# A change to a kernel

A Trainium2 kernel in Tile. Each change is traced through the code before it is run; then its result is given, and at the end why.

## The inputs

From the reference program:

~~~python
D_MODEL = 1024
BATCH = 1
SEQ = 1024
DEPTH = 2
N_META = 16
EPS = 1e-6
SSD_D_INNER = 2 * D_MODEL
SSD_HEAD_DIM = 64
SSD_HEADS = SSD_D_INNER // SSD_HEAD_DIM
SSD_GROUPS = 8
SSD_HPG = SSD_HEADS // SSD_GROUPS
SSD_STATE = 128
SSD_CONV = 4
SSD_CHUNK = 128
SSD_CONV_DIM = SSD_D_INNER + 2 * SSD_GROUPS * SSD_STATE
SSD_IN_DIM = SSD_D_INNER + SSD_CONV_DIM + SSD_HEADS
MLA_HEADS = 16
MLA_NOPE = 64
MLA_ROPE = 32
MLA_V = 64
MLA_QK = MLA_NOPE + MLA_ROPE
MLA_Q_RANK = 384
MLA_KV_RANK = 256
MLA_IN_DIM = MLA_Q_RANK + MLA_KV_RANK + MLA_ROPE
ROPE_THETA = 10000.0
ATTN_BLOCK = 128
D_FF = 4 * D_MODEL
N_SSD_LAYERS = (DEPTH + 1) // 2
N_MLA_LAYERS = DEPTH // 2
kernel_name = "hybrid_ssd_mla_meta_trunk"
_drawn_inputs = setup_inputs
def setup_inputs(seed: int = 0) -> dict:
    key = jax.random.key(seed)
    ks = jax.random.split(key, 24)
    f32 = jnp.float32
    def nrm(k, shape, fan_in):
        return jax.random.normal(k, shape, f32) * (fan_in ** -0.5)
    def gain(k, shape):
        return 1.0 + 0.02 * jax.random.normal(k, shape, f32)
    ns, nm = N_SSD_LAYERS, N_MLA_LAYERS
    dt0 = jnp.exp(jax.random.uniform(ks[7], (ns, SSD_HEADS), f32, np.log(1e-3), np.log(1e-1)))
    return {
        "x": jax.random.normal(ks[0], (BATCH, SEQ, D_MODEL), f32),
        "meta_tokens": jax.random.normal(ks[1], (N_META, D_MODEL), f32),
        "ln_mix": gain(ks[2], (DEPTH, D_MODEL)),
        "ln_mlp": gain(ks[3], (DEPTH, D_MODEL)),
        "ssd_w_in": nrm(ks[4], (ns, D_MODEL, SSD_IN_DIM), D_MODEL),
        "ssd_conv_w": nrm(ks[5], (ns, SSD_CONV, SSD_CONV_DIM), SSD_CONV),
        "ssd_conv_b": 0.02 * jax.random.normal(ks[6], (ns, SSD_CONV_DIM), f32),
        "ssd_dt_bias": dt0 + jnp.log(-jnp.expm1(-dt0)),
        "ssd_a_log": jnp.log(jax.random.uniform(ks[8], (ns, SSD_HEADS), f32, 1.0, 16.0)),
        "ssd_d": 1.0 + 0.1 * jax.random.normal(ks[9], (ns, SSD_HEADS), f32),
        "ssd_norm": gain(ks[10], (ns, SSD_D_INNER)),
        "ssd_w_out": nrm(ks[11], (ns, SSD_D_INNER, D_MODEL), SSD_D_INNER),
        "mla_w_in": nrm(ks[12], (nm, D_MODEL, MLA_IN_DIM), D_MODEL),
        "mla_q_a_norm": gain(ks[13], (nm, MLA_Q_RANK)),
        "mla_w_q_b": nrm(ks[14], (nm, MLA_Q_RANK, MLA_HEADS * MLA_QK), MLA_Q_RANK),
        "mla_kv_a_norm": gain(ks[15], (nm, MLA_KV_RANK)),
        "mla_w_kv_b": nrm(ks[16], (nm, MLA_KV_RANK, MLA_HEADS * (MLA_NOPE + MLA_V)), MLA_KV_RANK),
        "mla_q_norm": gain(ks[17], (nm, MLA_QK)),
        "mla_k_norm": gain(ks[18], (nm, MLA_QK)),
        "mla_w_out": nrm(ks[19], (nm, MLA_HEADS * MLA_V, D_MODEL), MLA_HEADS * MLA_V),
        "mlp_w_up": nrm(ks[20], (DEPTH, D_MODEL, D_FF), D_MODEL),
        "mlp_w_down": nrm(ks[21], (DEPTH, D_FF, D_MODEL), D_FF),
    }
def setup_inputs(seed=0):
    import zlib
    import numpy as np
    out = dict(_drawn_inputs(seed))
    spreads = {}
    factors = {'ln_mlp': 2.932,
     'ssd_norm': 3.664,
     'mla_q_a_norm': 8.0,
     'mla_kv_a_norm': 8.0,
     'mla_q_norm': 8.0,
     'mla_k_norm': 8.0}
    for name, (base, spread) in spreads.items():
        noise = np.random.default_rng([zlib.crc32(name.encode()), seed]).standard_normal(out[name].shape)
        drawn = base * np.exp(spread * noise) if base else spread * noise
        out[name] = __import__('jax').numpy.asarray(drawn.astype(out[name].dtype))
    for name, factor in factors.items():
        out[name] = (out[name] * factor).astype(out[name].dtype)
    return out
~~~

## The kernel

This version passes the check below. Parts that the changes do not touch are left out, as marked.

~~~python
import numpy as np
from contextlib import ExitStack
import concourse.bass as bass
import concourse.tile as tile
from concourse import mybir
from concourse.masks import make_identity
from concourse._compat import with_exitstack
F32 = mybir.dt.float32
F32R = mybir.dt.float32r
BF16 = mybir.dt.bfloat16
AF = mybir.ActivationFunctionType
ALU = mybir.AluOpType
AX = mybir.AxisListType
PSUM = bass.MemoryType.PSUM
DRAM = bass.MemoryType.DRAM
P = 128
D = 1024
KD = D // P
SEQ = 1024
META = 16
T = SEQ + META
# ... lines 22 to 27 stand in the diff
HPG = 4
HEADS = 32
CONVD = 4096
DFF = 4096
AH = 16
NOPE, ROPE, VD, QK = 64, 32, 64, 96
QR, KVR = 384, 256
NEG = -1.0e30
@with_exitstack
def trunk(ctx: ExitStack, tc, x, meta, ln_mix, ln_mlp, w_in, conv_w, conv_b, dt_bias, a_log, d_skip,
          ssd_norm, w_out, m_in, q_a_g, w_qb, kv_a_g, w_kvb, q_g, k_g, m_out, w_up, w_down,
          rope, out, dbg=None):
    nc = tc.nc
    V, S, G, PE = nc.vector, nc.scalar, nc.gpsimd, nc.tensor
    const = ctx.enter_context(tc.tile_pool(reuse_waits="tile", name="const", bufs=1))
    dram = ctx.enter_context(tc.tile_pool(reuse_waits="tile", name="dram", bufs=1, space=DRAM))
    right = ExitStack()
    actp = right.enter_context(tc.tile_pool(reuse_waits="tile", name="acts", bufs=1, side="right"))
    hn = actp.tile([P, KD, 2, T], F32R, name="hn")
    def x_rows(i):
        return meta if i == 0 else x[0, (i - 1) * P:i * P, :]
    xin_stack = ExitStack()
    xin = xin_stack.enter_context(tc.tile_pool(reuse_waits="tile", name="xin", bufs=4, side="right"))
    def x_load(i):
        xt = xin.tile([P, D], F32, name="xt")
        nc.sync.dma_start(xt[:CHUNKS[i][1], :], x_rows(i))
        return xt
    x_tiles = [x_load(i) for i in range(2)]
    g0 = xin.tile([P, D], F32, name="g0", bufs=1)
    nc.sync.dma_start(g0, ln_mix[0].partition_broadcast(P))
    x_tiles += [x_load(i) for i in range(2, 4)]
    ident = const.tile([P, P], F32, name="ident")
    make_identity(nc, ident)
    ones = const.tile([P, P], F32, name="ones")
    V.memset(ones, 1.0)
    tri = const.tile([P, P], F32, name="tri")
    G.affine_select(out=tri, in_=ones, compare_op=ALU.is_ge, fill=0.0, base=0,
                    pattern=[[1, P]], channel_multiplier=-1)
    mhalf = const.tile([P, 32], F32, name="mhalf")
    V.memset(mhalf, -0.5)
# ... lines 68 to 70 left out
    with tc.tile_pool(reuse_waits="tile", name="prows", bufs=1) as pr, \
            tc.tile_pool(reuse_waits="tile", name="prps", bufs=1, space=PSUM) as prps:
        rows = pr.tile([P, P], F32, name="rows")
        V.memset(rows, 0.0)
        for r0, src in ((R_MIX, ln_mix.rearrange("d (k p) -> (d k) p", p=P)),
# ... lines 76 to 80 left out
            nc.sync.dma_start(rows[r0:r0 + src.shape[0], :], src)
# ... lines 82 to 84 left out
        PE.transpose(tpp[:, 0, :], rows, ident)
        PE.transpose(tpp[:, 1, :], crow, ident)
        V.tensor_copy(prm, tpp[:, 0, :])
        V.tensor_scalar(cw, tpp[:, 1, :], 0.5, None, ALU.mult)
        V.tensor_scalar(prm[:, R_CB:R_CB + 32], prm[:, R_CB:R_CB + 32], 0.5, None, ALU.mult)
    def split_into(hi, lo, src, eng_hi, eng_lo):
        if eng_hi is S:
            S.copy(hi, src)
        else:
            eng_hi.tensor_copy(hi, src)
        eng_lo.tensor_tensor(lo, src, hi.bitcast(F32), ALU.subtract)
    def mm3(ps, pairs):
        n = len(pairs)
        for i, (whi, wlo, xhi, xlo) in enumerate(pairs):
            PE.matmul(ps, whi, xhi, start=i == 0, stop=False)
            PE.matmul(ps, whi, xlo, start=False, stop=False)
# ... lines 101 to 107 stand in the diff
        kt, m = src.shape[0] // P, src.shape[1]
        n = kt * m
        raw = wraw_pool.tile([P, WE], F32, name="wraw")
        nc.sync.dma_start(raw[:, :n].rearrange("p (k m) -> p k m", k=kt), src.rearrange("(k p) m -> p k m", p=P))
        hl = whl_pool.tile([P, 2, WE], F32R, name="whl")
        split_into(hl[:, 0, :n], hl[:, 1, :n], raw[:, :n], S, G)
        return [hl[:, i, :n].rearrange("p (k m) -> p k m", k=kt) for i in range(2)]
    def gain_split(h, row0, acts, sq_sum, pool, pieces):
        for k in range(KD):
            gn = prm[:, row0 + k:row0 + k + 1]
            for t0, n in pieces:
                ts = slice(t0, t0 + n)
                S.activation(acts[k][:, 0, ts], h[:, k, ts], AF.Copy, scale=gn)
                V.scalar_tensor_tensor(acts[k][:, 1, ts], h[:, k, ts], gn, acts[k][:, 0, ts].bitcast(F32),
                                       ALU.mult, ALU.subtract)
            for i, (t0, n) in enumerate(pieces):
                ts = slice(t0, t0 + n)
                if k == 0:
                    S.activation(sq_sum[:, ts], h[:, k, ts], AF.Square)
                else:
                    sq = pool.tile([P, 512], F32, name="sqk")[:, :n]
                    S.activation(sq, h[:, k, ts], AF.Square)
                    (V if k == KD - 1 or i == 0 else G).tensor_tensor(sq_sum[:, ts], sq_sum[:, ts], sq, ALU.add)
# ... lines 131 to 136 left out
    ssd = ExitStack()
    psm = ssd.enter_context(tc.tile_pool(reuse_waits="tile", name="psm", bufs=3, space=PSUM))
    psa = ssd.enter_context(tc.tile_pool(reuse_waits="tile", name="psa", bufs=2, space=PSUM))
    sp = ssd.enter_context(tc.tile_pool(reuse_waits="tile", name="sp", bufs=1))
    spb = ssd.enter_context(tc.tile_pool(reuse_waits="tile", name="spb", bufs=2))
    def proj_part(w, m, t0, n, evac):
        ps = psm.tile([P, 512], F32, name="psm")
# ... lines 144 to 148 left out
        for t0, n in THIRDS:
            proj_part(w, m, t0, n, evac)
    def x_chunk(i):
        c0, n = CHUNKS[i]
# ... lines 153 to 155 left out
        junk = xin.tile([P, D], F32, name="junk", bufs=1)
# ... lines 157 to 213 left out
    with tc.tile_pool(reuse_waits="tile", name="dtp", bufs=1) as dp:
# ... lines 215 to 231 left out
        done = 0
        for t0, n in THIRDS:
            if t0 == 0:
                for i in range(3):
                    x_chunk(i)
                done = 3
# ... lines 238 to 246 left out
        S.activation(e, e, AF.Exp, scale=-1.0)
# ... lines 248 to 269 left out
        for src, dst in ((v, dtk), (acs, ack)):
            ps = psa.tile([P, 9, HEADS], F32, name="tp")
# ... lines 272 to 283 left out
    spa = ssd.enter_context(tc.tile_pool(reuse_waits="tile", name="spa", bufs=2))
    def ssd_core(g, xT, bT, cT, zs):
        h0 = HPG * g
        gsq = spa.tile([P, T], F32, name="gsq")
        st = None
        for c, (c0, n) in enumerate(CHUNKS):
# ... lines 290 to 293 left out
            tp = psa.tile([P, 512], F32, name="tp")
# ... lines 295 to 341 left out
            sq = spa.tile([P, 2, P], F32, name="sq")
# ... lines 343 to 346 left out
        for t0, n in THIRDS:
            ps = psm.tile([P, 512], F32, name="psm")
            PE.matmul(ps[0:1, :n], ones[:, 0:1], gsq[:, t0:t0 + n], start=True, stop=True)
            S.copy(srow[:, t0:t0 + n], ps[0:1, :n])
# ... lines 351 to 353 left out
        V.tensor_scalar(gr, gr, 1.0 / 256.0, 4.0 * EPS, ALU.mult, ALU.add)
        G.tensor_tensor(gr, gr, mhalf[:TR, :TC], ALU.pow)
# ... lines 356 to 358 left out
    for g in range(GROUPS - 1):
        core = ssd_core(g, *cur)
        done = [0, 0]
        def between():
            done[0] += 1
            while done[1] * 6 < done[0] * 10:
                done[1] += 1
                next(core, None)
        cur = (*in_proj_bcx(g + 1, between), in_proj_z(g + 1, spa, between))
    right.close()
    right = ExitStack()
    hres = right.enter_context(tc.tile_pool(reuse_waits="tile", name="hres", bufs=1, side="right"))
    h = hres.tile([P, KD, T], F32, name="h")
    def out_cols(psp, name, acts, wsrc, m0, mn, pieces, first=False):
        whi, wlo = load_w(wsrc)
        for m in range(mn):
            ms = slice(m * P, (m + 1) * P)
            for t0, n in pieces:
                ts = slice(t0, t0 + n)
                ps = psp.tile([P, 512], F32, name=name)
                mm3(ps[:, :n], [(whi[:, k, ms], wlo[:, k, ms], a[:, 0, ts], a[:, 1, ts]) for k, a in enumerate(acts)])
                if first:
# ... lines 381 to 386 stand in the diff
        rb = spa.tile([P, T], F32, name="gsq")
        nc.sync.dma_start(rb, grs_d[g, :].partition_broadcast(P))
        raw = spa.tile([P, 2, T], F32, name="zs") if g % 2 == 0 else spb.tile([P, 2, T], F32, name="xT")
        nc.sync.dma_start(raw, gscr[g * 256:(g + 1) * 256, :].rearrange("(j p) t -> p j t", p=P))
        acts = []
        for j in range(2):
            k = 2 * g + j
            a = oap.tile([P, 2, T], F32R, name="oact")
            for t0, n in THIRDS:
                ts = slice(t0, t0 + n)
                V.scalar_tensor_tensor(raw[:, j, ts], raw[:, j, ts], prm[:, R_SN + k:R_SN + k + 1], rb[:, ts],
                                       ALU.mult, ALU.mult)
                split_into(a[:, 0, ts], a[:, 1, ts], raw[:, j, ts], S, G)
            acts.append(a)
# ... lines 401 to 407 stand in the diff
            xt = spb.tile([P, 3 + T], F32, name="pre")[:, :D]
            nc.sync.dma_start(xt[:n, :], x_rows(i))
            for b in range(2):
                ps = psm.tile([P, 4, P], F32, name="psm")
                for j in range(4):
                    PE.transpose(ps[:, j, :n], xt[:n, (4 * b + j) * P:(4 * b + j + 1) * P], ident[:n, :n])
                hs = h[:, 4 * b:4 * b + 4, c0:c0 + n]
                V.tensor_tensor(hs, hs, ps[:, :, :n], ALU.add)
            yield
    acts0 = ssd_acts(0)
    core = ssd_core(GROUPS - 1, *cur)
    outs = ssd_out(0, acts0, True)
    acts = ssd_acts(1)
    for i, _ in enumerate(core):
        if i in (1, 3):
            next(outs)
        if i == 4:
            outs = ssd_out(1, acts)
        if i in (5, 7):
            next(outs)
    res = residual()
    for g in range(2, GROUPS):
        for _ in ssd_out(g, ssd_acts(g)):
            next(res, None)
    for _ in res:
        pass
    ssd.close()
    oap_stack.close()
    if dbg == "ssd":
        for k in range(KD):
            nc.sync.dma_start(out[0, :, :].rearrange("t (k p) -> p k t", p=P)[:, k, :], h[:, k, META:])
        right.close()
        return
    def mlp(h, layer, pieces, tail=None):
        FC = 256
        with ExitStack() as st:
            ap_ = st.enter_context(tc.tile_pool(reuse_waits="tile", name="mact", bufs=KD))
            xs = [ap_.tile([P, 2, T], F32R, name="mx") for _ in range(KD)]
            one = st.enter_context(tc.tile_pool(reuse_waits="tile", name="mone", bufs=1))
            rb = one.tile([P, T], F32, name="rb")
            tp = st.enter_context(tc.tile_pool(reuse_waits="tile", name="mtmp", bufs=4))
            hp = st.enter_context(tc.tile_pool(reuse_waits="tile", name="mhid", bufs=4))
            pd = st.enter_context(tc.tile_pool(reuse_waits="tile", name="mpd", bufs=4, space=PSUM))
            pu = st.enter_context(tc.tile_pool(reuse_waits="tile", name="mpu", bufs=4, space=PSUM))
# ... lines 452 to 468 left out
            def up(c):
                hid = []
                for m in range(FC // P):
# ... lines 472 to 482 left out
                    hid.append(a)
                return hid
            def down(c, hid, order):
                for m0 in (0, 4):
                    whi, wlo = load_w(w_down[layer, c * FC:(c + 1) * FC, m0 * P:(m0 + 4) * P])
                    for m, (t0, n) in order:
                        ms = slice(m * P, (m + 1) * P)
                        ts = slice(t0, t0 + n)
# ... lines 491 to 493 left out
                        V.tensor_tensor(h[:, m0 + m, ts], h[:, m0 + m, ts], ps[:, :n], ALU.add)
# ... lines 495 to 497 left out
            for c in range(nch):
                cur = up(c)
                if prev is not None:
                    down(c - 1, prev, order)
                prev = cur
            if tail is None:
                down(nch - 1, prev, order)
            else:
                tail(lambda p: down(nch - 1, prev, [(m, p) for m in range(KD)]), pieces)
    mlp(h, 0, THIRDS)
    if dbg == "mlp0":
        for k in range(KD):
            nc.sync.dma_start(out[0, :, :].rearrange("t (k p) -> p k t", p=P)[:, k, :], h[:, k, META:])
        right.close()
        return
    oscr = dram.tile([D, T], F32, name="oscr")
    hspill2 = dram.tile([P, KD, T], F32, name="hspill2")
    sums_d = dram.tile([AH, SEQ], F32, name="sums_d")
    rec_d = dram.tile([AH, SEQ], F32, name="rec_d")
    NQ = SEQ // P
# ... lines 518 to 524 stand in the diff
    tabs = lat_stack.enter_context(tc.tile_pool(reuse_waits="tile", name="tabs", bufs=1))
    cos2 = tabs.tile([P, 9, ROPE], F32, name="cos2")
    sin2 = tabs.tile([P, 9, ROPE], F32, name="sin2")
    qg = tabs.tile([P, QK], F32, name="qg")
    kg = tabs.tile([P, QK], F32, name="kg")
    idb = cst.tile([P, P], BF16, name="idb")
    maskb = cst.tile([P, 2 * P], BF16, name="maskb")
    maskq = cst.tile([P, P], F32, name="maskq")
    V.tensor_copy(idb, ident)
    nc.sync.dma_start(qg, q_g.partition_broadcast(P).rearrange("p o d -> p (o d)"))
    nc.sync.dma_start(kg, k_g.partition_broadcast(P).rearrange("p o d -> p (o d)"))
    gcol = cst.tile([QK, 2], F32, name="gcol")
    V.memset(gcol, 1.0)
    nc.sync.dma_start(gcol[:NOPE, 0:1], q_g.rearrange("o d -> d o")[:NOPE, :])
    nc.sync.dma_start(gcol[:NOPE, 1:2], k_g.rearrange("o d -> d o")[:NOPE, :])
# ... lines 540 to 561 stand in the diff
        V.tensor_copy(maskb[:, P:], mk)
        G.affine_select(out=maskq, in_=ng, compare_op=ALU.is_gt, fill=0.0, base=0,
                        pattern=[[1, P]], channel_multiplier=-1)
    with ExitStack() as st:
        sm = st.enter_context(tc.tile_pool(reuse_waits="tile", name="asm", bufs=1))
        sqp = st.enter_context(tc.tile_pool(reuse_waits="tile", name="asq", bufs=3))
        pt = st.enter_context(tc.tile_pool(reuse_waits="tile", name="apt", bufs=1, space=PSUM))
        pp = st.enter_context(tc.tile_pool(reuse_waits="tile", name="aps", bufs=4, space=PSUM))
        hsq = sm.tile([P, T], F32, name="hsq")
        sq = [sm.tile([P, T], F32, name=f"asq{i}") for i in range(2)]
        kpT = sm.tile([ROPE, T], F32, name="kpT")
        ap_ = st.enter_context(tc.tile_pool(reuse_waits="tile", name="aact", bufs=KD))
        xs = [ap_.tile([P, 2, T], F32R, name="ax") for _ in range(KD)]
        gain_split(h, R_MIX + KD, xs, hsq, sqp, THIRDS)
# ... lines 576 to 582 stand in the diff
        for m in range(6):
            mw = P if m < 5 else ROPE
            whi, wlo = load_w(m_in[0, :, m * P:m * P + mw])
            for t0, n in THIRDS:
                ts = slice(t0, t0 + n)
                ps = pp.tile([P, 512], F32, name="aps")
                mm3(ps[:mw, :n], [(whi[:, k, :], wlo[:, k, :], xs[k][:, 0, ts], xs[k][:, 1, ts])
                                  for k in range(KD)])
                if m == 5:
                    V.tensor_copy(kpT[:, ts], ps[:ROPE, :n])
                    continue
                if m in (0, 3):
                    S.activation(sq[m // 3][:, ts], ps[:, :n], AF.Square)
                else:
                    sqt = sqp.tile([P, 512], F32, name="sqk")[:, :n]
                    S.activation(sqt, ps[:, :n], AF.Square)
                    G.tensor_tensor(sq[m // 3][:, ts], sq[m // 3][:, ts], sqt, ALU.add)
                dst = qlat[m] if m < 3 else kvlat[m - 3]
                gn = prm[:, R_QA + m:R_QA + m + 1]
                S.activation(dst[:, 0, ts], ps[:, :n], AF.Copy, scale=gn)
# ... lines 603 to 627 stand in the diff
            k2 = sm.tile([P, 9, ROPE], F32, name=f"k2{w_}")[pr_, cs_, :]
            V.tensor_tensor(kr, pe[pr_, cs_, :], bc(rh, nn, ROPE), ALU.mult)
            V.tensor_tensor(k2, kr, kr, ALU.mult)
            V.tensor_reduce(sp_, k2, AX.X, ALU.add)
            V.tensor_scalar(sp_, sp_, 1.0 / QK, EPS, ALU.mult, ALU.add)
            V.tensor_tensor(ek[pr_, cs_], sp_, msk, ALU.mult)
            V.tensor_tensor(kr, kr, kg[pr_, NOPE:].unsqueeze(1).to_broadcast([nn, w_, ROPE]), ALU.mult)
            V.tensor_tensor(kpe[pr_, cs_, :], kr, cos2[pr_, cs_, :], ALU.mult)
            V.tensor_tensor(k2[:, :, 0:hd], kr[:, :, hd:], sin2[pr_, cs_, 0:hd], ALU.mult)
            V.tensor_tensor(k2[:, :, hd:], kr[:, :, 0:hd], sin2[pr_, cs_, hd:], ALU.mult)
# ... lines 638 to 643 stand in the diff
    qTl = [hb.tile([P, SEQ], F32R, name=f"qTl{i}") for i in range(NB)]
    kTh = [hb.tile([P, T], F32R, name=f"kTh{i}") for i in range(NB)]
    kTl = [hb.tile([P, T], F32R, name=f"kTl{i}") for i in range(NB)]
    NV, VW = 3, VD + 2
    vh = [hb.tile([P, 9, 2, VW], F32R, name=f"vh{i}") for i in range(NV)]
    vl = [hb.tile([P, 9, 2, VD], F32R, name=f"vl{i}") for i in range(NV)]
    for i in range(NB):
        G.memset(kTh[i][QK:QK + 1, :].bitcast(F32), 1.0)
    for i in range(NV):
        G.memset(vh[i][:, :, :, VD:].bitcast(F32), 1.0)
    sml = att.enter_context(tc.tile_pool(reuse_waits="tile", name="asml", bufs=2))
    ptl = att.enter_context(tc.tile_pool(reuse_waits="tile", name="aptl", bufs=3))
    fin = att.enter_context(tc.tile_pool(reuse_waits="tile", name="afin", bufs=2))
    pst = att.enter_context(tc.tile_pool(reuse_waits="tile", name="pst", bufs=2, space=PSUM))
    ppv = att.enter_context(tc.tile_pool(reuse_waits="tile", name="ppv", bufs=1, space=PSUM))
    ppj = att.enter_context(tc.tile_pool(reuse_waits="tile", name="ppj", bufs=5, space=PSUM))
    kq_tiles = {}
    def proj_tok(ps, lat, w, c0, n):
        k_n = len(lat)
        for i in range(k_n):
            xh, xl = lat[i][:, 0, c0:c0 + n], lat[i][:, 1, c0:c0 + n]
            PE.matmul(ps, xh, w[0][:, i, :], start=i == 0, stop=False)
            PE.matmul(ps, xh, w[1][:, i, :], start=False, stop=False)
            PE.matmul(ps, xl, w[0][:, i, :], start=False, stop=i == k_n - 1)
    def prep_kv(p):
        wkv = load_w(w_kvb[0, :, p * 256:(p + 1) * 256])
# ... lines 670 to 682 stand in the diff
            S.copy(kt[:n, cs_, :, :NOPE], ps[:n, :w_, :, :NOPE])
            for i, c in enumerate(grp):
                vdh, vdl = vhp[:n, c, :, :VD], vlp[:n, c, :, :]
# ... lines 686 to 693 stand in the diff
            G.tensor_tensor(kq, kq, mhalf[pr_, 0:2 * w_].rearrange("p (c j) -> p c j", j=2), ALU.pow)
# ... lines 695 to 751 stand in the diff
            np_ = -(-nk // 512)
            step = 2 * (-(-nk // (2 * np_)))
            mx = sml.tile([P, 4], F32, name="mx", bufs=4)
            for b in range(np_):
                k0 = b * step
                n = min(step, nk - k0)
                ps = ppj.tile([P, 512], F32, name="ppj")
                last = b == np_ - 1
# ... lines 760 to 801 stand in the diff
                S.activation(pf[:n, :w_], ps[:n, :w_], AF.Exp, scale=float(QK) ** -0.5)
                (S.copy if c % 2 else V.tensor_copy)(ph[:n, :w_], pf[:n, :w_])
# ... lines 804 to 810 stand in the diff
        rc = fin.tile([P, NQ], F32, name="rc")
        nc.sync.dma_start(rc, sums_d[hh, :].rearrange("(p i) -> p i", i=NQ))
        V.reciprocal(rc, rc)
# ... lines 814 to 862 stand in the diff
        return
    mlp(h, 1, HALVES)
    with tc.tile_pool(reuse_waits="tile", name="oo", bufs=3) as oo, tc.tile_pool(name="opt", bufs=4, space=PSUM) as opt:
        for c in range(NQ):
            ot = oo.tile([P, D], F32, name="ot")
            for b in range(2):
                ps = opt.tile([P, 4, P], F32, name="otp")
                for i in range(4):
                    PE.transpose(ps[:, i, :], h[:, 4 * b + i, META + c * P:META + (c + 1) * P], ident)
                if b:
                    S.copy(ot[:, 512:], ps.rearrange("p i q -> p (i q)"))
                else:
                    V.tensor_copy(ot[:, :512], ps.rearrange("p i q -> p (i q)"))
            nc.sync.dma_start(out[0, c * P:(c + 1) * P, :], ot)
# ... lines 877 to 879 left out
def rope_table():
    inv = (1.0 / (10000.0 ** (np.arange(0, ROPE, 2, dtype=np.float32) / np.float32(ROPE)))).astype(np.float32)
# ... lines 882 to 884 left out
def kernel(**inputs):
# ... lines 886 to 890 left out
    host["rope"] = rope_table()
    for name, a in host.items():
        arrays[f"in_{name}_dram"] = a
        args.append(nc.dram_tensor(f"in_{name}_dram", a.shape, mybir.dt.from_np(a.dtype), kind="ExternalInput").ap())
    args.append(nc.dram_tensor("out_0_dram", (1, SEQ, D), F32, kind="ExternalOutput").ap())
# ... lines 896 to 899 left out
~~~

## The check

Each version is built for the chip and then run in the instruction-level simulator with its race detector on. The run must end, and the outputs must be finite and agree with the reference within bounds. A version can fail by a data race, a semaphore race, a deadlock, NaN or inf, wrong values, a read of memory that it has not written, or a refusal by the build. The simulator fills memory that was never written with NaN and refuses most reads of bytes that still belong to an earlier tile. Tile gives a tile its slot at its first write; tiles of one tag take their slots in the order in which the code first writes them, while other ready work may be reordered; a deadlock over slots is found when the kernel is built. The race detector takes semaphore waits and drains, with what follows from them, as order. Queue order serves between TensorE's matmuls and transposes, except in the row-tile case below; on another engine it does not order a compute instruction's write after an earlier compute instruction's read, whatever the distance. It also counts as data races, when nothing orders them, two engines on one PSUM bank and 32-partition quadrant, reads included; two matmuls from different row tiles of one tiling mode into one bank and quadrant; and two Pool instructions in which different Q7 cores both read or both write the same 16 partitions, the cores being counted from each operand's start partition. A wait on an engine's compute instruction covers its earlier compute instructions. Most reads of SBUF or PSUM bytes last written under another tensor's name are refused, padding included.

## Change 1, to the kernel above

~~~diff
--- before.py
+++ after.py
@@ -22,6 +22,7 @@
 EPS = 1e-6
 THIRDS = [(0, 348), (348, 346), (694, 346)]
 HALVES = [(META, 512), (META + 512, 512)]
+KCHUNKS = [(P * i, P) for i in range(SEQ // P)] + [(SEQ, META)]
 CHUNKS = [(0, META)] + [(META + P * i, P) for i in range(SEQ // P)]
 INNER = 2048
 GROUPS = 8
@@ -101,7 +102,7 @@
             PE.matmul(ps, wlo, xhi, start=False, stop=i == n - 1)
     def bc(ap, n, rep):
         return ap.unsqueeze(2).to_broadcast([n, ap.shape[1], rep])
-    WE = 1024
+    WE = 1152
     wraw_pool = ctx.enter_context(tc.tile_pool(reuse_waits="tile", name="wraw", bufs=2))
     whl_pool = ctx.enter_context(tc.tile_pool(reuse_waits="tile", name="whl", bufs=2))
     def load_w(src):
@@ -381,6 +382,7 @@
                     S.copy(h[:, m0 + m, ts], ps[:, :n])
                 else:
                     V.tensor_tensor(h[:, m0 + m, ts], h[:, m0 + m, ts], ps[:, :n], ALU.add)
+                yield
     oap_stack = ExitStack()
     oap = oap_stack.enter_context(tc.tile_pool(reuse_waits="tile", name="oacts", bufs=4, side="right"))
     def ssd_acts(g):
@@ -401,7 +403,9 @@
         return acts
     def ssd_out(g, acts, first=False):
         for m0 in (0, 4):
-            out_cols(psm, "psm", acts, w_out[0, g * 256:(g + 1) * 256, m0 * P:(m0 + 4) * P], m0, 4, THIRDS, first)
+            for _ in out_cols(psm, "psm", acts, w_out[0, g * 256:(g + 1) * 256, m0 * P:(m0 + 4) * P],
+                              m0, 4, THIRDS, first):
+                pass
             yield
     def residual():
         for i, (c0, n) in enumerate(CHUNKS):
@@ -518,7 +522,7 @@
     att = ExitStack()
     cst = att.enter_context(tc.tile_pool(reuse_waits="tile", name="acst", bufs=1))
     kpe = cst.tile([P, 9, ROPE], F32, name="kpe")
-    eq = cst.tile([P, 9], F32, name="eq")
+    eq = cst.tile([P, NQ], F32, name="eq")
     ek = cst.tile([P, 9], F32, name="ek")
     rkv = cst.tile([P, 9], F32, name="rkv")
     lat_stack = ExitStack()
@@ -540,22 +544,26 @@
     qcos = cst.tile([P, NQ, ROPE], F32, name="qcos")
     qsin = cst.tile([P, NQ, ROPE], F32, name="qsin")
     hd = ROPE // 2
+    KSPANS = ((slice(0, P), slice(0, 8), P), (slice(0, META), slice(8, 9), META))
     with tc.tile_pool(reuse_waits="tile", name="atmp", bufs=1) as tp:
         rp = tp.tile([P, 9, ROPE], F32, name="rp")
-        nc.sync.dma_start(rp[:META, 0, :], rope[0:META, :])
-        nc.sync.dma_start(rp[:, 1:9, :], rope[META:T, :].rearrange("(c p) d -> p c d", p=P))
+        nc.sync.dma_start(rp[:, 0:8, :], rope[0:SEQ, :].rearrange("(c p) d -> p c d", p=P))
+        nc.sync.dma_start(rp[:META, 8, :], rope[SEQ:T, :])
+        rq = tp.tile([P, NQ, ROPE], F32, name="rq")
+        nc.sync.dma_start(rq, rope[META:T, :].rearrange("(c p) d -> p c d", p=P))
         ng = tp.tile([P, P], F32, name="ng")
         V.memset(ng, NEG)
         mk = tp.tile([P, P], F32, name="mk")
-        for pr_, cs_ in ((slice(0, META), slice(0, 1)), (slice(0, P), slice(1, 9))):
+        for pr_, cs_, _ in KSPANS:
             V.tensor_copy(cos2[pr_, cs_, 0:hd], rp[pr_, cs_, 0:hd])
             V.tensor_copy(cos2[pr_, cs_, hd:], rp[pr_, cs_, 0:hd])
             V.tensor_scalar(sin2[pr_, cs_, 0:hd], rp[pr_, cs_, hd:], -1.0, None, ALU.mult)
             V.tensor_copy(sin2[pr_, cs_, hd:], rp[pr_, cs_, hd:])
         qgr = qg[:, NOPE:].unsqueeze(1).to_broadcast([P, NQ, ROPE])
-        V.tensor_tensor(qcos, cos2[:, 1:9, :], qgr, ALU.mult)
-        V.tensor_tensor(qsin[:, :, 0:hd], sin2[:, 1:9, 0:hd], qgr[:, :, hd:], ALU.mult)
-        V.tensor_tensor(qsin[:, :, hd:], sin2[:, 1:9, hd:], qgr[:, :, 0:hd], ALU.mult)
+        V.tensor_tensor(qcos[:, :, 0:hd], rq[:, :, 0:hd], qgr[:, :, 0:hd], ALU.mult)
+        V.tensor_tensor(qcos[:, :, hd:], rq[:, :, 0:hd], qgr[:, :, hd:], ALU.mult)
+        V.scalar_tensor_tensor(qsin[:, :, 0:hd], rq[:, :, hd:], -1.0, qgr[:, :, hd:], ALU.mult, ALU.mult)
+        V.tensor_tensor(qsin[:, :, hd:], rq[:, :, hd:], qgr[:, :, 0:hd], ALU.mult)
         V.tensor_copy(maskb[:, 0:P], ng)
         G.affine_select(out=mk, in_=ng, compare_op=ALU.is_gt, fill=0.0, base=0,
                         pattern=[[-1, P]], channel_multiplier=1)
@@ -576,7 +584,6 @@
         nc.sync.dma_start(hspill2[:, :, META:], h[:, :, META:])
         right.close()
         prep_stack = ExitStack()
-        wk = prep_stack.enter_context(tc.tile_pool(reuse_waits="tile", name="awk", bufs=2, side="right"))
         latp = prep_stack.enter_context(tc.tile_pool(reuse_waits="tile", name="alat", bufs=1, side="right"))
         kvlat = [latp.tile([P, 2, T], F32R, name=f"kvl{i}") for i in range(KVR // P)]
         qlat = [latp.tile([P, 2, T], F32R, name=f"ql{i}") for i in range(QR // P)]
@@ -603,25 +610,28 @@
                 V.scalar_tensor_tensor(dst[:, 1, ts], ps[:, :n], gn, dst[:, 0, ts].bitcast(F32),
                                        ALU.mult, ALU.subtract)
         tok = []
-        for i, src in enumerate((hsq, sq[0], sq[1])):
-            ps = pt.tile([P, 4 * 8 + P], F32, name=f"ptk{i}")
-            for c, (c0, n) in enumerate(CHUNKS):
-                PE.matmul(ps[:n, 4 * c:4 * c + P], src[:, c0:c0 + n], ones, start=True, stop=True)
-            tok.append(ps[:, 0:36].rearrange("p (c f) -> p c f", f=4)[:, :, 0])
+        for b, sets in enumerate((((hsq, CHUNKS[1:]), (sq[0], CHUNKS[1:])), ((hsq, KCHUNKS), (sq[1], KCHUNKS)))):
+            ps = pt.tile([P, 2, 4 * 8 + P], F32, name=f"ptk{b}")
+            for i, (src, chunks) in enumerate(sets):
+                for c, (c0, n) in enumerate(chunks):
+                    PE.matmul(ps[:n, i, 4 * c:4 * c + P], src[:, c0:c0 + n], ones, start=True, stop=True)
+                tok.append(ps[:, i, 0:36].rearrange("p (c f) -> p c f", f=4)[:, :, 0])
         pe = pt.tile([P, 9, ROPE], F32, name="pe")
-        for c, (c0, n) in enumerate(CHUNKS):
+        for c, (c0, n) in enumerate(KCHUNKS):
             PE.transpose(pe[:n, c, :], kpT[:, c0:c0 + n], ident[:ROPE, :ROPE])
-        for pr_, cs_, nn in ((slice(0, META), slice(0, 1), META), (slice(0, P), slice(1, 9), P)):
+        msq = sm.tile([P, NQ], F32, name="msq")
+        V.tensor_scalar(msq, tok[0][:, 0:NQ], EPS / D, EPS * EPS, ALU.mult, ALU.add)
+        V.scalar_tensor_tensor(eq, tok[1][:, 0:NQ], 1.0 / QR, msq, ALU.mult, ALU.add)
+        V.tensor_scalar(eq, eq, EPS, None, ALU.mult)
+        for pr_, cs_, nn in KSPANS:
             w_ = cs_.stop - cs_.start
             def small(name):
                 return sm.tile([P, 9], F32, name=f"{name}{w_}")[pr_, cs_]
             msh, rh, msk, sqk, sp_ = [small(n_) for n_ in ("msh", "rh", "msk", "sqk", "spe")]
-            V.tensor_scalar(msh, tok[0][pr_, cs_], 1.0 / D, EPS, ALU.mult, ALU.add)
+            V.tensor_scalar(msh, tok[2][pr_, cs_], 1.0 / D, EPS, ALU.mult, ALU.add)
             G.tensor_tensor(rh, msh, mhalf[pr_, 0:w_], ALU.pow)
             V.tensor_scalar(msh, msh, EPS, None, ALU.mult)
-            V.scalar_tensor_tensor(eq[pr_, cs_], tok[1][pr_, cs_], 1.0 / QR, msh, ALU.mult, ALU.add)
-            V.tensor_scalar(eq[pr_, cs_], eq[pr_, cs_], EPS, None, ALU.mult)
-            V.scalar_tensor_tensor(msk, tok[2][pr_, cs_], 1.0 / KVR, msh, ALU.mult, ALU.add)
+            V.scalar_tensor_tensor(msk, tok[3][pr_, cs_], 1.0 / KVR, msh, ALU.mult, ALU.add)
             G.tensor_tensor(rkv[pr_, cs_], msk, mhalf[pr_, 0:w_], ALU.pow)
             V.tensor_tensor(sqk, msk, rkv[pr_, cs_], ALU.mult)
             kr = sm.tile([P, 9, ROPE], F32, name=f"kr{w_}")[pr_, cs_, :]
@@ -638,6 +648,7 @@
             V.tensor_tensor(kpe[pr_, cs_, :], kpe[pr_, cs_, :], k2, ALU.add)
             V.tensor_tensor(kpe[pr_, cs_, :], kpe[pr_, cs_, :], bc(sqk, nn, ROPE), ALU.mult)
     lat_stack.close()
+    wk = prep_stack.enter_context(tc.tile_pool(reuse_waits="tile", name="awk", bufs=2, side="right"))
     hb = att.enter_context(tc.tile_pool(reuse_waits="tile", name="hb", bufs=1))
     NB = 3
     qTh = [hb.tile([P, SEQ], F32R, name=f"qTh{i}") for i in range(NB)]
@@ -670,13 +681,13 @@
         kt = kq_tiles["k", p] = wk.tile([P, 9, 2, QK], F32, name="kt")
         ksq = sml.tile([P, 9, 2], F32, name="ksq")
         vhp, vlp = vh[p % NV], vl[p % NV]
-        for grp in ([0], [1, 2], [3, 4], [5, 6], [7, 8]):
-            n = CHUNKS[grp[0]][1]
+        for grp in ([0, 1], [2, 3], [4, 5], [6, 7], [8]):
+            n = KCHUNKS[grp[0]][1]
             w_ = len(grp)
             cs_ = slice(grp[0], grp[0] + w_)
             ps = ppj.tile([P, 2, 2, P], F32, name="ppj")
             for i, c in enumerate(grp):
-                proj_tok(ps[:n, i, :, :], kvlat, wkv, CHUNKS[c][0], n)
+                proj_tok(ps[:n, i, :, :], kvlat, wkv, KCHUNKS[c][0], n)
             sq = wk.tile([P, 2, 2, QK], F32, name="sqt", bufs=2)
             S.activation(sq[:n, :w_, :, :NOPE], ps[:n, :w_, :, :NOPE], AF.Square)
             V.tensor_reduce(ksq[:n, cs_, :], sq[:n, :w_, :, :NOPE], AX.X, ALU.add)
@@ -686,8 +697,8 @@
                 S.activation(vdh, ps[:n, i, :, NOPE:], AF.Copy, scale=rkv[:n, c:c + 1])
                 V.scalar_tensor_tensor(vdl, ps[:n, i, :, NOPE:], rkv[:n, c:c + 1], vdh.bitcast(F32),
                                        ALU.mult, ALU.subtract)
-            yield
-        for pr_, cs_, n in ((slice(0, META), slice(0, 1), META), (slice(0, P), slice(1, 9), P)):
+            yield 0.66 * w_
+        for pr_, cs_, n in KSPANS:
             w_ = cs_.stop - cs_.start
             kq = ksq[pr_, cs_, :]
             V.scalar_tensor_tensor(kq, kq, 1.0 / QK, bc(ek[pr_, cs_], n, 2), ALU.mult, ALU.add)
@@ -695,57 +706,59 @@
             for j in range(2):
                 V.tensor_tensor(kt[pr_, cs_, j, :NOPE], kt[pr_, cs_, j, :NOPE], bc(ksq[pr_, cs_, j], n, NOPE), ALU.mult)
                 G.tensor_tensor(kt[pr_, cs_, j, NOPE:], kpe[pr_, cs_, :], bc(ksq[pr_, cs_, j], n, ROPE), ALU.mult)
-        yield
-    def prep_q(p):
-        wq = load_w(w_qb[0, :, p * 192:(p + 1) * 192])
-        qt = kq_tiles["q", p] = wk.tile([P, NQ, 2, QK], F32, name="qt")
-        qsq = sml.tile([P, NQ, 2], F32, name="qsq")
-        for b in range(NQ // 2):
-            ps = ppj.tile([P, 2, 192], F32, name="ppj")
-            for i in range(2):
-                proj_tok(ps[:, i, :], qlat, wq, META + (2 * b + i) * P, P)
-            sq = wk.tile([P, 2, 2, QK], F32, name="sqt", bufs=2)
-            psv = ps.rearrange("p c (j d) -> p (c j) d", d=QK)
-            S.activation(sq.rearrange("p c j d -> p (c j) d"), psv, AF.Square)
-            V.tensor_reduce(qsq[:, 2 * b:2 * b + 2, :], sq, AX.X, ALU.add)
-            S.copy(qt[:, 2 * b:2 * b + 2, :, :].rearrange("p c j d -> p (c j) d"), psv)
-            yield
-        V.scalar_tensor_tensor(qsq, qsq, 1.0 / QK, bc(eq[:, 1:9], P, 2), ALU.mult, ALU.add)
-        G.tensor_tensor(qsq, qsq, mhalf[:, 0:16].rearrange("p (c j) -> p c j", j=2), ALU.pow)
-        for j in range(2):
+        yield 0
+    QH = 4
+    def prep_q(r):
+        wq = load_w(w_qb[0, :, r * QH * QK:(r + 1) * QH * QK])
+        qt = kq_tiles["q", r] = wk.tile([P, NQ, QH, QK], F32, name="qt", bufs=1)
+        qsq = sml.tile([P, NQ, QH], F32, name="qsq")
+        for c in range(NQ):
+            ps = ppj.tile([P, QH, QK], F32, name="ppj")
+            proj_tok(ps, qlat, wq, META + c * P, P)
+            sq = wk.tile([P, QH, QK], F32, name="sqt", bufs=2)
+            S.activation(sq, ps, AF.Square)
+            V.tensor_reduce(qsq[:, c, :], sq, AX.X, ALU.add)
+            S.copy(qt[:, c, :, :], ps)
+            yield 1.47
+        V.scalar_tensor_tensor(qsq, qsq, 1.0 / QK, bc(eq, P, QH), ALU.mult, ALU.add)
+        G.tensor_tensor(qsq, qsq, mhalf.rearrange("p (c j) -> p c j", j=QH), ALU.pow)
+        for j in range(QH):
             tr = wk.tile([P, NQ, ROPE], F32, name="tr", bufs=1)
             qr = qt[:, :, j, NOPE:]
             G.tensor_tensor(tr[:, :, 0:hd], qr[:, :, hd:], qsin[:, :, 0:hd], ALU.mult)
             G.tensor_tensor(tr[:, :, hd:], qr[:, :, 0:hd], qsin[:, :, hd:], ALU.mult)
             G.tensor_tensor(qr, qr, qcos, ALU.mult)
             G.tensor_tensor(qr, qr, tr, ALU.add)
-        qtv = qt.rearrange("p c j d -> p (c j) d")
-        V.tensor_tensor(qtv, qtv, bc(qsq.rearrange("p c j -> p (c j)"), P, QK), ALU.mult)
-        yield
+            if j % 2:
+                qtv = qt[:, :, j - 1:j + 1, :]
+                for c in (0, 4):
+                    V.tensor_tensor(qtv[:, c:c + 4], qtv[:, c:c + 4],
+                                    qsq[:, c:c + 4, j - 1:j + 1].unsqueeze(3).to_broadcast([P, 4, 2, QK]), ALU.mult)
+        yield 0
     def prep_head(hh):
-        j, s = hh % 2, hh % NB
-        kt, qt = kq_tiles["k", hh // 2], kq_tiles["q", hh // 2]
-        for grp in ([0], [1, 2, 3, 4], [5, 6, 7, 8]):
+        j, jq, s = hh % 2, hh % QH, hh % NB
+        kt, qt = kq_tiles["k", hh // 2], kq_tiles["q", hh // QH]
+        for grp in ([0, 1, 2, 3], [4, 5, 6, 7], [8]):
             ps = ppj.tile([P, 512], F32, name="ppj")
-            c0 = CHUNKS[grp[0]][0]
+            c0 = KCHUNKS[grp[0]][0]
             w_ = 0
             for c in grp:
-                n = CHUNKS[c][1]
+                n = KCHUNKS[c][1]
                 PE.transpose(ps[:QK, w_:w_ + n], kt[:n, c, j, :], ident[:n, :n])
                 w_ += n
             S.activation(kTh[s][:QK, c0:c0 + w_], ps[:QK, :w_], AF.Copy, scale=gcol[:, 1:2])
             V.scalar_tensor_tensor(kTl[s][:QK, c0:c0 + w_], ps[:QK, :w_], gcol[:, 1:2],
                                    kTh[s][:QK, c0:c0 + w_].bitcast(F32), ALU.mult, ALU.subtract)
-            yield
+            yield 0.3
         for b in range(2):
             ps = ppj.tile([P, 512], F32, name="ppj")
             for i in range(4):
-                PE.transpose(ps[:QK, i * P:(i + 1) * P], qt[:, 4 * b + i, j, :], ident)
+                PE.transpose(ps[:QK, i * P:(i + 1) * P], qt[:, 4 * b + i, jq, :], ident)
             bs = slice(b * 512, (b + 1) * 512)
             S.activation(qTh[s][:QK, bs], ps[:QK, :], AF.Copy, scale=gcol[:, 0:1])
             V.scalar_tensor_tensor(qTl[s][:QK, bs], ps[:QK, :], gcol[:, 0:1], qTh[s][:QK, bs].bitcast(F32),
                                    ALU.mult, ALU.subtract)
-            yield
+            yield 0.3
         mcol = sml.tile([P, NQ], F32, name="mcol")
         for i in range(NQ):
             nk = META + P * (i + 1)
@@ -760,42 +773,43 @@
                 PE.matmul(ps[:, :n], qTh[s][:QK, i * P:(i + 1) * P], kTh[s][:QK, k0:k0 + n], start=True, stop=True)
                 V.tensor_reduce(mx[:, b:b + 1], ps[:, :n - P if last else n], AX.X, ALU.max)
                 if last:
-                    junk = sml.tile([P, P], F32, name="junk")
+                    junk = sml.tile([P, P], F32, name="junk", bufs=1)
                     V.tensor_tensor_reduce(out=junk, in0=ps[:, n - P:n], in1=maskq, scale=1.0, scalar=mx[:, b:b + 1],
                                            op0=ALU.add, op1=ALU.max,
                                            accum_out=mcol[:, i:i + 1] if np_ == 1 else mx[:, np_:np_ + 1])
             if np_ > 1:
                 V.tensor_reduce(mcol[:, i:i + 1], mx[:, :np_ + 1], AX.X, ALU.max)
-            yield
+            yield 0.3
         ps = ppj.tile([P, P], F32, name="ppj")
         PE.transpose(ps[:NQ, :], mcol, ident)
-        mrow = sml.tile([NQ, P], F32R, name="mrow")
+        mrow = sml.tile([NQ, P], F32R, name="mrow", bufs=1)
         V.tensor_scalar(mrow, ps[:NQ, :], -1.0, None, ALU.mult)
         nc.sync.dma_start(qTh[s][QK:QK + 1, :].bitcast(F32).rearrange("o (i q) -> o i q", i=NQ), mrow.bitcast(F32))
-        yield
+        yield 0.1
     def attend(hh):
         p, j, s = hh // 2, hh % 2, hh % NB
         vhp, vlp = vh[p % NV], vl[p % NV]
         ou = fin.tile([P, SEQ], F32, name="ou")
         for half in range(2):
             po = ppv.tile([P, 512], F32, name="ppv")
-            kbs = list(range(0, 5 + 4 * half))
-            for c in kbs:
-                c0, n = CHUNKS[c]
-                d = c - 1 - 4 * half
-                x0 = 0 if d < 0 else min(P * d, 256)
+            p0 = META + 512 * half
+            nkb = 5 + 4 * half
+            for c in range(nkb):
+                c0, n = KCHUNKS[c]
+                x0 = max(0, c0 - p0)
+                if 64 < 512 - x0 < 256:
+                    x0 = 256
                 w_ = 512 - x0
                 ks_, qs_ = slice(c0, c0 + n), slice(512 * half + x0, 512 * half + 512)
-                diag = c > 0 and d >= 0
+                off = p0 + x0 - c0
+                diag = off < P
                 ps = pst.tile([P, 512], F32, name="pst")
                 PE.matmul(ps[:n, :w_], kTh[s][:QK, ks_], qTl[s][:QK, qs_], start=True, stop=False)
                 PE.matmul(ps[:n, :w_], kTl[s][:QK, ks_], qTh[s][:QK, qs_], start=False, stop=False)
                 PE.matmul(ps[:n, :w_], kTh[s][:QK + 1, ks_], qTh[s][:QK + 1, qs_], start=False, stop=not diag)
                 if diag:
-                    if d == 3:
-                        PE.matmul(ps[:, 0:2 * P], idb, maskb, start=False, stop=True)
-                    else:
-                        PE.matmul(ps[:, 0:P], idb, maskb[:, P:], start=False, stop=True)
+                    mw = min(w_, P - off)
+                    PE.matmul(ps[:n, :mw], idb[:, :n], maskb[:, P + off:P + off + mw], start=False, stop=True)
                 ph = ptl.tile([P, 512], F32R, name="ph")
                 pl = ptl.tile([P, 512], F32R, name="pl")
                 pf = ptl.tile([P, 512], F32, name="pf")
@@ -804,7 +818,7 @@
                 (V if c % 3 == 1 else G).tensor_tensor(pl[:n, :w_], pf[:n, :w_], ph[:n, :w_].bitcast(F32), ALU.subtract)
                 PE.matmul(po[:VW, x0:], vhp[:n, c, j, :], ph[:n, :w_], start=c == 0, stop=False)
                 PE.matmul(po[:VD, x0:], vlp[:n, c, j, :], ph[:n, :w_], start=False, stop=False)
-                PE.matmul(po[:VW, x0:], vhp[:n, c, j, :], pl[:n, :w_], start=False, stop=c == kbs[-1])
+                PE.matmul(po[:VW, x0:], vhp[:n, c, j, :], pl[:n, :w_], start=False, stop=c == nkb - 1)
                 yield
             S.copy(ou[:VD + 1, 512 * half:512 * half + 512], po[:VD + 1, :])
         nc.sync.dma_start(sums_d[hh:hh + 1, :], ou[VD:VD + 1, :])
@@ -814,49 +828,64 @@
         nc.sync.dma_start(rec_d[hh, :].rearrange("(p i) -> p i", i=NQ), rc)
         for half in range(2):
             hs = slice(512 * half, 512 * half + 512)
-            rb = fin.tile([VD, 512], F32, name="rb", bufs=1)
+            rb = ptl.tile([P, 512], F32, name="pf")[:VD, :]
             nc.sync.dma_start(rb, rec_d[hh, hs].partition_broadcast(VD))
             G.tensor_tensor(ou[:VD, hs], ou[:VD, hs], rb, ALU.mult)
         nc.sync.dma_start(oscr[hh * VD:(hh + 1) * VD, META:], ou[:VD, :])
-    def interleave(main, side, n_main, n_side):
-        done = 0
-        for i, _ in enumerate(main):
-            while done * n_main < (i + 1) * n_side:
-                next(side, None)
-                done += 1
-        for _ in side:
-            pass
     def chain(*gens):
         for g in gens:
             yield from g
-    for _ in chain(prep_q(0), prep_kv(0), prep_q(1), prep_kv(1), prep_head(0), prep_head(1)):
-        pass
-    for hh in range(AH):
-        side, n_side = [], 0
-        if hh // 2 + 2 < AH // 2:
-            side.append((prep_q if hh % 2 else prep_kv)(hh // 2 + 2))
-            n_side += 5 if hh % 2 else 6
-        if hh + 2 < AH:
-            side.append(prep_head(hh + 2))
-            n_side += 14
-        interleave(attend(hh), chain(*side), 14, n_side)
-    prep_stack.close()
-    att.close()
-    hres1 = ctx.enter_context(tc.tile_pool(reuse_waits="tile", name="hres1", bufs=1, side="right"))
-    h = hres1.tile([P, KD, T], F32, name="h1")
-    nc.sync.dma_start(h[:, :, META:], hspill2[:, :, META:])
-    with tc.tile_pool(reuse_waits="tile", name="oa1", bufs=4) as oap, tc.tile_pool(name="or1", bufs=3) as orp, \
-            tc.tile_pool(reuse_waits="tile", name="ops", bufs=4, space=PSUM) as ops:
+    def paced(main, n_main, side, total):
+        spent = 0.0
+        for i, _ in enumerate(main):
+            while spent * n_main < (i + 1) * total:
+                step = next(side, None)
+                if step is None:
+                    break
+                spent += step
+        for _ in side:
+            pass
+    def out_proj():
+        nonlocal h
+        prep_stack.close()
+        hres1 = ctx.enter_context(tc.tile_pool(reuse_waits="tile", name="hres1", bufs=1, side="right"))
+        h = hres1.tile([P, KD, T], F32, name="h1")
+        nc.sync.dma_start(h[:, :, META:], hspill2[:, :, META:])
+        oap = oacts.enter_context(tc.tile_pool(reuse_waits="tile", name="oa1", bufs=3, side="right"))
+        orp = oacts.enter_context(tc.tile_pool(reuse_waits="tile", name="or1", bufs=2, side="right"))
         for kk in range(4):
             acts = []
             for k in (2 * kk, 2 * kk + 1):
                 raw = orp.tile([P, SEQ], F32, name="oraw")
                 nc.sync.dma_start(raw, oscr[k * P:(k + 1) * P, META:])
                 a = oap.tile([P, 2, T], F32R, name="oact")
-                split_into(a[:, 0, META:], a[:, 1, META:], raw, S, G)
+                for t0, n in HALVES:
+                    split_into(a[:, 0, t0:t0 + n], a[:, 1, t0:t0 + n], raw[:, t0 - META:t0 - META + n], S, G)
                 acts.append(a)
             for m0 in (0, 4):
-                out_cols(ops, "ops", acts, m_out[0, kk * 256:(kk + 1) * 256, m0 * P:(m0 + 4) * P], m0, 4, HALVES)
+                for _ in out_cols(ppj, "ppj", acts, m_out[0, kk * 256:(kk + 1) * 256, m0 * P:(m0 + 4) * P],
+                                  m0, 4, HALVES):
+                    yield 1.3
+    oacts = ExitStack()
+    outs = out_proj()
+    for _ in chain(prep_q(0), prep_kv(0), prep_kv(1), prep_head(0), prep_head(1)):
+        pass
+    CH, CK, CQ = 4.2, 5.9, 11.8
+    NW = AH // QH
+    for r in range(NW):
+        h0 = QH * r
+        main = chain(*[attend(h0 + i) for i in range(QH)])
+        if r < NW - 1:
+            side = chain(prep_head(h0 + 2), prep_kv(2 * r + 2), prep_head(h0 + 3), prep_q(r + 1),
+                         prep_head(h0 + 4), prep_kv(2 * r + 3), prep_head(h0 + 5))
+            paced(main, 14 * QH, side, 4 * CH + 2 * CK + CQ)
+        else:
+            side = chain(prep_head(h0 + 2), prep_head(h0 + 3), (next(outs) for _ in range(48)))
+            paced(main, 14 * QH, side, 2 * CH + 48 * 1.3)
+    for _ in outs:
+        pass
+    att.close()
+    oacts.close()
     if dbg == "mla":
         for k in range(KD):
             nc.sync.dma_start(out[0, :, :].rearrange("t (k p) -> p k t", p=P)[:, k, :], h[:, k, META:])
~~~

### Trace

1. Hunks in order.
 - `KCHUNKS`: key chunks from token 0, the 16-token one last. `WE` 1024→1152 widens `wraw`, `whl`.
 - `out_cols` becomes a generator; `ssd_out` drains it.
 - `eq` is [P, 8]; rope tables go key-chunked, with a new `rq` for queries.
 - `wk` is opened after `lat_stack.close()`, right side, above `alat`.
 - Token sums sit in two PSUM tiles `ptk0`, `ptk1` [P,2,160]; new `msq`.
 - `prep_kv`, `prep_q` (four heads, `qt` bufs=1) and `prep_head` yield costs.
 - `attend` gets a new mask; `rb` takes the `pf` tag; `junk` and `mrow` go to one buffer.
 - `out_proj` is a generator using `ppj` and right-side pools; `paced` replaces `interleave`.

2. Does the wider weight row fit its new use? `prep_q` loads `w_qb[0, :, r*384:(r+1)*384]`: kt = 3, m = 384, n = 1152 = `WE`. The loop over 24 PSUM-group calls in `ssd_out` is exhausted by `for _ in ... pass`, so the SSD output keeps its order.

3. Space in attention, bytes per partition.
 - `wraw` 9216, `whl` 18432.
 - `hb`: 24576 + 24960 + 14256 + 13824 = 77616.
 - `ptl` 18432; `fin` 8192 + 64; `sml` about 1664; `acst` about 4672.
 - Latents 41600; `wk`: 13824 + 3072 + 12288 + 1024 = 30208.
 - Printed constants plus two parameter tiles, about 2688.
 - The sum is about 212784 of about 208 KiB. Relative to before: +3072 weights, +128 `qsq`, −32 `eq`, −1024 `junk`/`mrow`, −2048 `rb`, or about +96. It fits narrowly, subject to constants on left-out lines. The SSD phase total cannot be formed.

4. Rope and token sums. `qcos` halves are cos times `qgr[0:hd]` and `qgr[hd:]`; `qsin` is −sin·`qgr[hd:]` and sin·`qgr[0:hd]`, the earlier values. Each `ptk` tile is 1280 bytes, inside one bank. Chunk c leaves its own column 4c when the next writes 4c+4 onward; every matmul has start=True, which by the Trainium skill's PSUM page clears bits and not data, so the first set survives the second. `KSPANS` reads column 32 only on rows 0–15, written by chunk 8. `msq` folds to EPS·(hsq/D+EPS), and `eq` matches. Each VectorE instruction takes one PSUM input.

5. Mask in `attend`. Allowed is k ≤ off + q.
 - First, c=0 half 0: off 16, mw 112, columns 144 to 256 of `maskb`.
 - Middle, c=3: x0 = 368 leaves 144, so x0 = 256, off = −112, mw 240, columns 16 to 256, the first 112 all NEG.
 - Last, c=8 half 1: x0 496, w 16, off 0, 16 key rows.
 All stay inside the 256 columns and are right. Fourteen yields per head: 5 + 9.

6. Rotating tags. Is `qt` with one buffer rewritten while needed? `prep_q(r+1)` follows `prep_head(h0+3)`, the last reader of `qt[r]`. `kt` of pair 2r+2 replaces pair 2r, whose heads were prepared in the previous window; pair 2r+3 replaces 2r+1 after head h0+3. `vh` slot for pair 2r+3 is that of 2r; it starts at cost 29.7, after both of that pair's heads. These close.

7. The fixed tiles `kTh[s]`, `kTl[s]`, `qTh[s]`, `qTl[s]` with s = hh % 3 are not rotated, so a write emitted before a read simply supplies that read. Does `prep_head(h0+3)` begin only after `attend(h0)` has emitted its reads, both being one slot? In windows 0 to 2 the rate is 40.4/56 = 0.721. `prep_head(h0+2)` costs 13·0.3 + 0.1 = 4.0; `prep_kv` costs 5.94. At i=12 the limit is 9.379 and spent goes 9.28 to 9.94. At i=13 the limit is 10.1: the zero step, then the first step of `prep_head(h0+3)`. All fourteen tiles of `attend(h0)` are by then emitted. `prep_head(h0+4)` starts at 25.7, past i=28, and `prep_head(h0+5)` at 35.64, past i=42. These windows hold.

8. The last window, h0=12, has another chain: `chain(prep_head(h0 + 2), prep_head(h0 + 3), (next(outs) ...))`, with no `prep_kv` between. Total is 8.4 + 62.4 = 70.8, a rate of 1.264 per main step.
 - i=0: limit 1.264, spent 1.5. i=1: 2.529, spent 2.7. i=2: 3.793, spent 3.9.
 - i=3: limit 5.057. The step 0.1 ends head 14 at 4.0; then four steps of head 15 run, to 5.2.
 Head 15 has s = 0, and `attend(12)` has s = 12 % 3 = 0. Those four steps write all of `kTh[0]`, `kTl[0]` and the first half of `qTh[0]`, `qTl[0]` after only four of the fourteen tiles of head 12.

9. What head 12 then reads. At i=4 (c=4, half 0) keys and queries are head 15's. At i=4 the second query half is also written, so half 1 from i=5 uses head 15 throughout. The `mrow` DMA is emitted at i=6 after c=1, so c=0,1 of half 1 meet head 12's maximum and later tiles head 15's. Values are multiplied by head 12's `vh`. Tile orders these accesses as traced, so there is no race and nothing unwritten: head 12's output for queries 512–1023 is simply wrong. Can it overflow? The query and key gains are 8 each, so scaled scores spread about 64; exceeding another head's maximum by 88 in fp32 is possible for some row, but needs a far tail over only 256 keys. Finite is likelier.

10. Does the output projection read heads not yet written? 48 steps are 3 × 16, that is kk = 0..2, heads 0–11, all written in earlier windows; kk=3 runs after the main chain. `prep_stack.close()` comes after the last `prep_head`; the new right-side pools need 33280 + 24960 + 8192 = 66432, below 71808 released. `nonlocal h` rebinds the name that `out_cols` uses. These close.

11. Weighing. The slot collision of heads 15 and 12 happens on every schedule, fixed by program order. It spoils half the queries of one of sixteen heads, enough to leave the bounds. Space close to the limit and an overflow in the exponent are lesser possibilities. The forecast is finite wrong values.

Verdict before the run: it gives wrong values (chance of passing: 4 in 100).

### Result

The version produced NaN or inf.

~~~text
NonfiniteError: dt.float32@pst_23364_set:[[512, 128], [1, 512]]_acted has 4 nonfinite elements, 0.006103515625%
~~~

## Trying a fix

Step 8 found this fault: head 15 enters slot 0 inside `attend(12)`. The 4 nonfinite elements of the [128, 512] `pst` tile are the `AF.Exp` overflow that step 9 thought less likely. The repair must end head 12's reads before head 15's first write.

~~~diff
--- before.py
+++ after.py
@@ -881,6 +881,8 @@
             paced(main, 14 * QH, side, 4 * CH + 2 * CK + CQ)
         else:
-            side = chain(prep_head(h0 + 2), prep_head(h0 + 3), (next(outs) for _ in range(48)))
-            paced(main, 14 * QH, side, 2 * CH + 48 * 1.3)
+            paced(attend(h0), 14, prep_head(h0 + 2), CH)
+            main = chain(*[attend(h0 + i) for i in range(1, QH)])
+            side = chain(prep_head(h0 + 3), (next(outs) for _ in range(48)))
+            paced(main, 14 * (QH - 1), side, CH + 48 * 1.3)
     for _ in outs:
         pass
~~~

The first `paced` call exhausts `attend(12)` before `prep_head(15)` starts, whatever the costs. Head 15 is then complete within three of the 42 remaining main steps, before `attend(15)`, and `prep_stack.close()` still follows it. The 48 output steps still read heads 0 to 11 only. No space is added. The main risk is a fault that the overflow hid later, in the output projection running beside attention or in the reused right-side bytes. Chance of passing: 88 in 100.

The patched version passed the check.

The pass confirms that ending `attend(12)` before `prep_head(15)` removes the nonfinite values; the patched version was not run on a chip, and the message does not show which head and key chunk the named `pst` tile held. The patch cures the fault and adds no more order than slot 0 needs. It gives up preparing head 15 and starting the output projection beside head 12. Windows 0 to 2 are correct with the printed costs, as step 7 counts, but `prep_head(h0 + 3)` starts there right after the last tile of `attend(h0)`, so a changed cost could break them.

## Why change 1 failed

The deciding rule comes from the code: a fixed tile holds whatever program order last wrote, so a slot chosen by `s = hh % NB` may be refilled only after its last reader is emitted. The kernel before the change protected the slot by preparing no head but `hh + 2` beside `attend(hh)` and draining both before the next head. A chip would execute the same order and be harmed; not run.

The trace in hindsight. Steps 7 and 8 reached the cause; the outcome failed in step 9: "needs a far tail over only 256 keys. Finite is likelier."

That counted keys for one row. With the stale maxima, c=0 and c=1 of half 1 are two [128, 512] tiles, 131072 scores. With both gains near 8, scaled scores spread about 64, as the step said, so an excess of 88.7 is only about 1.4 spreads. A row maximum over 529 to 1040 keys lies near 3 spreads, so a score near 4.4 is needed. Under a roughly normal spread that is a few in a million, about one hit, and low row maxima raise it. A few infinities were therefore to be expected, and the printed factors and shapes gave the estimate.

Step 9 also limits the damage to queries 512–1023; c=4 of half 0 has x0 = 496, so queries 496–511 are hit too. Step 11 ranked overflow as lesser without this count.

To carry over. When a side generator fills fixed slots chosen by `hh % NB`, check for every window, above all the one with a different chain, that the slot's last reader is emitted first. If a softmax maximum can be another head's, count the overflow chance over all scores in the tiles.
